# A change to a kernel

A Trainium2 kernel in Tile. Each change is traced through the code before it is run; then its result is given, and at the end why.

## The inputs

From the reference program:

~~~python
D_MODEL = 1024
BATCH = 1
SEQ = 512
DEPTH = 2
HEAD_DIM = 64
GRID_W = 64
Q_BLOCK = 128
ROPE_THETA = 10000.0
NORM_EPS = 1e-6
NEG_INF = -1e30
NUM_BUCKETS = 32
REL_MAX_DISTANCE = 1024
MLA_HEADS = 4
MLA_NOPE_DIM = 64
MLA_ROPE_DIM = 32
MLA_QK_DIM = MLA_NOPE_DIM + MLA_ROPE_DIM
MLA_V_DIM = 64
MLA_Q_RANK = 256
MLA_KV_RANK = 128
DIL_HEADS = 4
DIL_PATTERNS = ((128, 1), (512, 4), (2048, 16))
DIL_BLOCK = max(w // (2 * d) for w, d in DIL_PATTERNS)
GQA_HEADS = 4
GQA_KV_HEADS = 2
GQA_GROUP = GQA_HEADS // GQA_KV_HEADS
AXIAL_DIM = HEAD_DIM // 2
DIFF_HEADS = 4
DIFF_QK_DIM = HEAD_DIM // 2
DIFF_V_DIM = HEAD_DIM
NUM_BIAS_HEADS = DIL_HEADS + DIFF_HEADS
D_MIX = MLA_HEADS * MLA_V_DIM + DIL_HEADS * HEAD_DIM + GQA_HEADS * HEAD_DIM + DIFF_HEADS * DIFF_V_DIM
IN_COLS = sum(IN_SIZES)
N_GROUPS = 4
EXPERTS_PER_GROUP = 4
N_EXPERTS = N_GROUPS * EXPERTS_PER_GROUP
TOP_K = 2
D_FF_EXPERT = 512
kernel_name = 'hybrid_parallel_head_encoder'
~~~

The reference program's inputs, by name, type and shape:

~~~text
x: float32 [1, 512, 1024]
rel_bias: float32 [32, 8]
norm1_g: float32 [2, 1024]
w_in: float32 [2, 1024, 2464]
mla_q_norm_g: float32 [2, 256]
mla_kv_norm_g: float32 [2, 128]
mla_w_uq: float32 [2, 256, 384]
mla_w_ukv: float32 [2, 128, 512]
mla_qk_g: float32 [2, 2, 96]
dil_qk_g: float32 [2, 2, 64]
gqa_qk_g: float32 [2, 2, 64]
diff_qk_g: float32 [2, 2, 32]
diff_lambda: float32 [2, 4, 32]
diff_subln_g: float32 [2, 64]
mix_beta: float32 [2, 1024]
w_out: float32 [2, 1024, 1024]
norm2_g: float32 [2, 1024]
router_group_w: float32 [2, 1024, 4]
router_group_b: float32 [2, 4]
router_expert_w: float32 [2, 1024, 16]
router_expert_b: float32 [2, 16]
expert_w_gate: float32 [2, 16, 1024, 512]
expert_w_up: float32 [2, 16, 1024, 512]
expert_w_down: float32 [2, 16, 512, 1024]
~~~

## The kernel

This version passes the check below. Parts that the changes do not touch are left out, as marked.

~~~python
import math
from contextlib import ExitStack
import numpy as np
import concourse.bass as bass
import concourse.tile as tile
from concourse import mybir
from concourse._compat import with_exitstack
FT = mybir.dt.float32
FR = mybir.dt.float32r
BF = mybir.dt.bfloat16
I32 = mybir.dt.int32
AF = mybir.ActivationFunctionType
OP = mybir.AluOpType
AX = mybir.AxisListType
S = 512
D = 1024
NT = 4
EPS = 1e-6
NE = 16
# ... lines 20 to 31 stand in the diff
@with_exitstack
def hybrid_encoder(ctx: ExitStack, tc: tile.TileContext, I: dict, out: bass.AP, depth=2, dbg=None):
    nc = tc.nc
    V, A, G, PE, SP = nc.vector, nc.scalar, nc.gpsimd, nc.tensor, nc.sync
    cst = ctx.enter_context(tc.tile_pool(name="cst", bufs=1))
    wp = ctx.enter_context(tc.tile_pool(name="wp", bufs=4))
    drm = ctx.enter_context(tc.tile_pool(name="drm", bufs=1, space=bass.MemoryType.DRAM))
    ps = ctx.enter_context(tc.tile_pool(name="ps", bufs=2, space=bass.MemoryType.PSUM))
    ctx.enter_context(tc.manual_schedule())
    x_sb = cst.tile([128, NT, D], FT, name="x_sb")
# ... lines 42 to 45 left out
    iota = cst.tile([128, CAP], FT, name="iota")
    desc = cst.tile([128, 4], FT, name="desc")
    tokf = cst.tile([128, NT + 1], FT, name="tokf")
    tokb = cst.tile([128, NT, 2], BF, name="tokb")
# ... lines 50 to 58 left out
    def bias_steps(pq):
        with tc.tile_pool(name="bias", bufs=1, side="right", reuse_waits="tile") as bp:
# ... lines 61 to 68 left out
                    oh = bp.tile([32, 256], FT, name="oh")
# ... lines 70 to 83 left out
    def rstd(pool, ss, n, inv, name, E=V):
        x = "" if E is V else "g"
        v = pool.tile([128, n], FT, name=name + "v", tag="rsv" + x, bufs=1)
        y = pool.tile([128, n], FT, name=name + "y", tag=name + "y")
        f = pool.tile([128, n], FT, name=name + "f", tag="rsf" + x, bufs=1)
        ti = pool.tile([128, n], I32, name=name + "i", tag="rsi" + x, bufs=1)
        V.tensor_scalar(v, ss, inv, EPS, op0=OP.mult, op1=OP.add)
        V.tensor_scalar(ti, v.bitcast(I32), 1, None, op0=OP.logical_shift_right)
        V.tensor_scalar(y.bitcast(I32), ti, -1, 0x5f3759df, op0=OP.mult, op1=OP.add)
        for _ in range(3):
            if E is V:
                V.scalar_tensor_tensor(f, v, -0.5, y, op0=OP.mult, op1=OP.mult)
                V.tensor_tensor(f, f, y, op=OP.mult)
                V.scalar_tensor_tensor(y, f, 1.5, y, op0=OP.add, op1=OP.mult)
            else:
                E.tensor_tensor(f, y, y, op=OP.mult)
                E.tensor_tensor(f, f, v, op=OP.mult)
                E.tensor_scalar(f, f, -0.5, 1.5, op0=OP.mult, op1=OP.add)
                E.tensor_tensor(y, y, f, op=OP.mult)
        return y
    def split(hi, lo, src, E=V):
        A.activation(hi, src, AF.Copy)
        E.tensor_tensor(lo, src, hi.bitcast(FT), op=OP.subtract)
    class Weights:
        RAW, HL = 3, 6
        def __init__(self):
# ... lines 110 to 129 stand in the diff
                    r = pool.tile([128, 1024], FT, name="raw", bufs=bufs)[:, :k * n]
                elif self.spare and u < self.spare_upto:
                    self.where[u] = r = self.spare.pop(0)
# ... lines 133 to 139 stand in the diff
            while self.done < min(upto, self.loaded) and self.done < self.used + self.HL - self.held:
                u = self.done
                src, k, n, moe = self.spec[u]
                hi = wp.tile([128, 1024], FR, name="hi", bufs=self.HL)[:, :k * n]
                lo = wp.tile([128, 1024], FR, name="lo", bufs=self.HL)[:, :k * n]
                split(hi, lo, self.raw.pop(u), E)
                r = self.where.pop(u)
                if isinstance(r, bass.AP):
                    self.spare.append(r)
                self.hl[u] = (hi.rearrange("p (k n) -> p k n", k=k), lo.rearrange("p (k n) -> p k n", k=k))
                self.done += 1
                self.load(len(self.spec))
# ... lines 152 to 154 left out
        def room(self, n):
            self.held += n
            return [tuple(wp.tile([128, 1024], FR, name=nm, bufs=self.HL) for nm in ("hi", "lo")) for _ in range(n)]
        def free(self, upto):
            for u in range(self.used, upto):
# ... lines 160 to 165 stand in the diff
        us = [W.add(wv[:, k0:k0 + per, c:c + n], per, n, moe)
              for c in range(c0, c0 + parts * n, n) for k0 in range(0, kc, per)]
        wbase[key] = (us, per, n)
    def rows(key):
        us, per, n = wbase[key]
        return [(W.get(u)[0][:, j], W.get(u)[1][:, j]) for u in us for j in range(per)]
    MOE_ORDER = [(e, m) for i in range(NE + 1)
# ... lines 173 to 192 left out
    def mm3(pt, lhs, ws, first=True, last=True):
        n, tot = 0, 3 * len(ws)
        for (lh, ll), (wh, wl) in zip(lhs, ws):
            for a, b in ((lh, wh), (lh, wl), (ll, wh)):
                PE.matmul(pt, a, b, start=first and n == 0, stop=last and n == tot - 1)
                n += 1
    def turn(srcs, tag="tr"):
        pt = ps.tile([128, 512], FT, name="ptr", tag=tag)
        for i, s in enumerate(srcs):
            c = s.shape[-1]
            PE.transpose(pt[:c, i * 128:(i + 1) * 128], s, ident)
        return pt
    LATER = 100.0
    def warm(n):
        if n:
            pw = ps.tile([128, 512], FT, name="pw", tag="mm")
            for _ in range(n):
                PE.matmul(pw[:, :256], tri[:, 0], tri.rearrange("p a b -> p (a b)"), start=True, stop=True)
    class Filler:
        def __init__(self):
            self.q = []
        def add(self, gen):
            self.q.append(gen)
        def pump(self, budget):
            while self.q and budget > 0:
                try:
                    step = next(self.q[0])
                    budget -= 100 if step == 'turn' else step
                except StopIteration:
                    self.q.pop(0)
        def flush_but(self):
            while self.q:
                try:
                    if next(self.q[0]) == 'turn' and len(self.q) == 1:
                        break
                except StopIteration:
                    self.q.pop(0)
        def flush(self):
            self.pump(1e9)
    F = Filler()
    finish_x = None
    h2d = drm.tile([S, D], FT, name="h2d")
    xd = drm.tile([S, D], FT, name="xd")
    posd = drm.tile([2, S, NE], FT, name="posd")
    for layer in range(depth):
        last = layer == depth - 1
        dest = out.rearrange("b t d -> (b t) d") if last else xd
        stream = dest.rearrange("(t p) d -> p t d", p=128)
        lam_init = 0.8 - 0.6 * math.exp(-0.3 * layer)
        lg = cst.tile([128, NT, 20], FT, name="lg")
        moe_units = [u for e, m in MOE_ORDER for u in wbase[layer, e, m][0]]
        cm, cs = ExitStack(), ExitStack()
        with ExitStack() as c2:
            pq = c2.enter_context(tc.tile_pool(name=f"pq{layer}", bufs=1, space=bass.MemoryType.PSUM, reuse_waits="tile"))
# ... lines 247 to 264 stand in the diff
                    gt = gains[nm] = ap_.tile([128, n], FT, name=nm)
                    G.dma_start(gt, _bcast(I[nm][layer]))
                for nm, n in (('mla_qk_g', 96), ('dil_qk_g', 64), ('gqa_qk_g', 64), ('diff_qk_g', 32)):
                    gt = gains[nm] = ap_.tile([128, 2, n], FT, name=nm)
# ... lines 269 to 282 left out
                lt = sm.tile([128, 512], FT, name="sq", bufs=1)[:, :64].rearrange("p (a b) -> p a b", a=2)
# ... lines 284 to 297 left out
                    sq = sm.tile([128, 512], FT, name="sq", bufs=1)
# ... lines 299 to 319 left out
                h = ap_.tile([128, S], FR, name="qkh", bufs=5)
                l = ap_.tile([128, S], FR, name="qkl", bufs=5)
# ... lines 322 to 324 left out
            ring = {}
            def stacked(nm, j):
                if not ring:
                    a, b = ap_.tile([128, 3, S], FR, name="rq", tag="qm"), ap_.tile([128, 3, S], FR, name="rk", tag="km")
                    c, d = (ap_.tile([128, 2, S], FR, name=f"r{i}", tag=i) for i in ("vm", "v1"))
                    ring['qk'] = [c[:, 0], c[:, 1], a[:, 0], a[:, 1], a[:, 2], b[:, 0], d[:, 0], d[:, 1]]
# ... lines 331 to 337 stand in the diff
                def lower():
                    V.tensor_tensor(st[:, :, at:at + 32], src, st[:, :, :32].bitcast(FT), op=OP.subtract)
                def turned():
                    pt = turn([st[:, t].bitcast(FT) for t in range(NT)], "mm")
# ... lines 342 to 344 left out
            QK, TP = {}, {}
# ... lines 346 to 378 left out
            with ExitStack() as c3:
                hp = c3.enter_context(tc.tile_pool(name=f"hp{layer}", bufs=1, side="right", reuse_waits="tile"))
# ... lines 381 to 398 left out
                ss = sm.tile([128, NT], FT, name="ss1")
                rs, hs = {}, {}
                def square(t):
                    j = sm.tile([128, 512], FT, name="sq", bufs=1)
# ... lines 403 to 416 left out
                    pm = ps.tile([128, 512], FT, name="pm", tag="mm")[:, :n]
# ... lines 418 to 439 left out
                            sq = sm.tile([128, 512], FT, name="sq", bufs=1)
# ... lines 441 to 456 left out
                    pm = ps.tile([128, 512], FT, name="pm", tag="mm")
                    mm3(pm[:, :384], [(cT[c][0][:, ts_], cT[c][1][:, ts_]) for c in range(2)], rows((layer, 'uq')))
                    A.activation(qm[:, t].rearrange("p h d -> p (h d)"), pm[:, :384], AF.Copy)
                    pm = ps.tile([128, 512], FT, name="pm", tag="mm")
# ... lines 461 to 578 left out
                for _ in side:
                    pass
                del TP['hp']
            with ExitStack() as c3:
# ... lines 583 to 588 stand in the diff
                    Y[mi] = bp_.tile([128, NT, 256], FT, name="y", bufs=2)
                late = dict(wr=bp_.tile([128, 8, 20], FT, name="wr"), brg=bp_.tile([128, 28], FT, name="br"))
                late['beta'] = bp_.tile([128, D], FT, name="beta")
                new_m(0)
# ... lines 593 to 605 left out
                def beta_steps():
# ... lines 607 to 610 left out
                    yield 0
                class Unit:
                    def __init__(self, t, heads, v, bias, st):
                        self.t, self.heads, self.v, self.bias, self.st = t, heads, v, bias, st
# ... lines 615 to 621 stand in the diff
                            sc = pq.tile([128, S], FT, name="sc", tag="sc", bufs=3)
                            ts_ = slice(t * 128, (t + 1) * 128)
                            if len(qt) == 2:
                                PE.matmul(sc, qt[c][:, ts_], kt[c], start=True, stop=True)
# ... lines 626 to 660 left out
                    def turn(self):
                        pt = turn([self.p[:, k * 128:(k + 1) * 128] for k in range(NT)])
                        self.pT = tp.tile([128, S], FT, name="pT", bufs=2)
                        if self.t in (PTV if len(self.es) == 2 else (1, 3)):
                            V.tensor_copy(self.pT, pt)
                        else:
                            A.activation(self.pT, pt, AF.Copy)
                    def values(self):
# ... lines 669 to 677 stand in the diff
                    def head_out(self):
# ... lines 679 to 684 stand in the diff
                    split(mh[:, c], ml[:, c], pt)
                def finish(mi):
                    y, sl = Y[mi], slice(mi * 256, (mi + 1) * 256)
                    ss_ = sm.tile([128, NT], FT, name="yss")
                    if mi == 2:
                        for t in range(NT):
# ... lines 691 to 699 stand in the diff
                            G.tensor_tensor(sq, y[:, t:t + 2], y[:, t:t + 2], op=OP.mult)
                            yield LATER
                            V.tensor_reduce(ss_[:, t:t + 2], sq, axis=AX.X, op=OP.add)
                        r = rstd(sm, ss_, NT, 1.0 / 256, "yr", G)
# ... lines 704 to 706 left out
                            G.tensor_tensor(y[:, t], y[:, t], late['beta'][:, sl], op=OP.mult)
                            yield LATER
                    if mi:
                        new_m(mi)
                    for c in range(2):
                        yield LATER
# ... lines 713 to 743 stand in the diff
                             for mi in mis for c in range(2)], rows((layer, 'out', mis[0], n)))
                    xs = x_sb[:, t, n * 512:(n + 1) * 512]
                    V.tensor_tensor(xs, xs, pm, op=OP.add)
                def outproj_steps(mis, order):
                    for i, (t, n) in enumerate(order):
                        outproj(mis, t, n)
                        if t == NT - 1:
                            W.free(wbase[layer, 'out', mis[0], n][0][-1] + 1)
# ... lines 752 to 770 stand in the diff
                                           ap=[[1023, 128], [1, 896]]))
                    return T
                TP['load'] = toep
                def part(q, sl):
                    return (q[0][sl], q[1][sl]) if isinstance(q, tuple) else q[sl]
                def ysl(mi, h):
                    if mi not in Y:
                        new_y(mi)
                    return Y[mi][:, :, h * 64:(h + 1) * 64]
# ... lines 780 to 791 stand in the diff
                for k, hd in enumerate(heads):
# ... lines 793 to 803 stand in the diff
                    for hd, j in todo.pop(i, []):
                        f = prepare(hd, j)
                        if f:
# ... lines 807 to 816 left out
                    for u in at(i, 1):
                        u.join()
                    while lows:
# ... lines 820 to 914 stand in the diff
            pq = c2.enter_context(tc.tile_pool(name=f"pr{layer}", bufs=2, space=bass.MemoryType.PSUM, reuse_waits="tile"))
            mp = c2.enter_context(tc.tile_pool(name=f"mo{layer}", bufs=1, side="right", reuse_waits="tile"))
# ... lines 917 to 924 stand in the diff
            B5 = [128, R5, 4]
            lv = lg.rearrange("p t (r e) -> p (t r) e", e=4)
            dsc = desc[:, None, :].to_broadcast(B5)
# ... lines 928 to 955 left out
            pos = mp.tile([128, NT, NE], FT, name="pos")
# ... lines 957 to 964 left out
            parts = mp.tile([128, NT, NE, 5], BF, name="parts")
# ... lines 966 to 981 left out
            def weights():
# ... lines 983 to 987 left out
                V.tensor_tensor(gap, mx2, mx1, op=OP.subtract)
                g4 = sm.tile([128, NT, 4], FT, name="g4")
                V.tensor_tensor(g4, gap.rearrange("p (t r) -> p t r", t=NT)[:, :, 1:], o1[:, :, 0], op=OP.mult)
# ... lines 991 to 996 stand in the diff
                wa = sm.tile([128, NT], FT, name="wa")
                V.tensor_scalar(wa, e2, 1.0, None, op0=OP.add)
                V.reciprocal(wa, wa)
                V.tensor_tensor(wt[:, :, 0], wa, gw, op=OP.mult)
                V.tensor_tensor(wt[:, :, 1], wt[:, :, 0], e2, op=OP.mult)
                first = sm.tile([128, NT, NE], FT, name="first")
                V.tensor_tensor(first, M, E2, op=OP.subtract)
                V.tensor_tensor(first, first, wt[:, :, 0:1].to_broadcast([128, NT, NE]), op=OP.mult)
                V.tensor_tensor(gate, E2, wt[:, :, 1:2].to_broadcast([128, NT, NE]), op=OP.mult)
                V.tensor_tensor(gate, gate, first, op=OP.add)
                in_parts(parts, gate, first)
# ... lines 1008 to 1014 stand in the diff
                def __init__(self, g, hots):
                    self.g, self.hots = g, hots
                def lists(self, parts, rows=True, gates=True):
                    c0, c1 = 0 if rows else 2, 5 if gates else 2
                    pl = pq.tile([128, 8], FT, name="pli", tag="pv")
                    for t in range(NT):
                        PE.matmul(pl[:CAP, c0:c1], self.hots[t], parts(t)[:, c0:c1], start=t == 0, stop=t == NT - 1)
                    if rows:
                        row, ix = sm.tile([128, 1], FT, name="row", bufs=2), sm.tile([128, 1], I32, name="ix", bufs=6)
                        V.tensor_reduce(row[:CAP], pl[:CAP, 0:2], axis=AX.X, op=OP.add)
                        V.tensor_scalar(ix[:CAP], row[:CAP], 8192.0, None, op0=OP.add)
                        self.rows = bass.IndirectOffsetOnAxis(ap=ix[:CAP, 0:1], axis=0)
                    if gates:
                        w = sm.tile([128, 1], FT, name="w", bufs=6)
                        V.tensor_reduce(w[:CAP], pl[:CAP, 2:5], axis=AX.X, op=OP.add)
                        self.w = w[:CAP]
# ... lines 1031 to 1033 left out
                def turn(self):
                    self.xh = sm.tile([128, 8, CAP], FR, name="xh", bufs=2)
                    self.xl = sm.tile([128, 8, CAP], FR, name="xl", bufs=2)
                    for k in range(0, 8, 4):
                        pt = ps.tile([128, 4, CAP], FT, name="ptg", tag="tr")
                        for j in range(4):
                            PE.transpose(pt[:, j], self.g[:CAP, (k + j) * 128:(k + j + 1) * 128], ident[:CAP, :CAP])
                        split(self.xh[:, k:k + 4], self.xl[:, k:k + 4], pt)
# ... lines 1042 to 1081 left out
            def overflow():
# ... lines 1083 to 1090 left out
                with tc.If(rounds > 1):
# ... lines 1092 to 1094 left out
                    with tc.For_i(1, rounds):
                        V.tensor_scalar(off, off, float(CAP), None, op0=OP.add)
                        with tc.For_i(0, NE) as e:
# ... lines 1098 to 1122 left out
                            for n in range(2):
                                for k in range(4):
                                    mm3(x.pd[n], [(x.hh[:, k], x.hl[:, k])],
                                        [weight(Wd[one, k * 128:(k + 1) * 128, n * 512:(n + 1) * 512]
                                                .rearrange("o p n -> (o p) n"))], first=k == 0, last=k == 3)
# ... lines 1128 to 1151 stand in the diff
                for i, u in enumerate(us):
                    W.split(u + 1)
                    end = e == NE - 1 and m != 'g'
                    if m == 'd':
# ... lines 1156 to 1168 left out
                    upto = moe_units[-1] + 1
                    if end and m == 'd' and i > 1:
                        upto += W.RAW
                    W.split(min(u + (AHEAD if end else W.HL), upto), G if (m, i) in GS and not end else V)
                    if m == 'g' and i == TH and e > 0:
# ... lines 1174 to 1183 stand in the diff
                        SP.dma_start(g1, _bcast(I['norm1_g'][layer + 1]))
                    if m == 'u' and i == 0 and e == NE - 1 and not last:
                        pt = ps.tile([128, NT, 128], FT, name="pto", tag="tr")
                        for t in range(NT):
# ... lines 1188 to 1206 left out
                        py = pq.tile([128, 512], FT, name="py", tag="sc", bufs=3)
# ... lines 1208 to 1211 left out
        W.moe_pools, W.spare = [], []
# ... lines 1213 to 1225 left out
    mult = (n <= 64).astype(np.int32) + ((n <= 256) & (n % 4 == 0)) + (n % 16 == 0)
# ... lines 1227 to 1236 left out
    pos = np.arange(S)
# ... lines 1238 to 1266 left out
    outs = []
# ... lines 1268 to 1275 left out
~~~

## The check

Each version is built for the chip and then run in the instruction-level simulator with its race detector on. The run must end, and the outputs must be finite and agree with the reference within bounds. A version can fail by a data race, a semaphore race, a deadlock, NaN or inf, wrong values, a read of memory that it has not written, or a refusal by the build. The simulator fills memory that was never written with NaN and refuses most reads of bytes that still belong to an earlier tile. Tile gives a tile its slot at its first write; tiles of one tag take their slots in the order in which the code first writes them, while other ready work may be reordered; a deadlock over slots is found when the kernel is built.

## Change 1, to the kernel above

~~~diff
--- before.py
+++ after.py
@@ -20,12 +20,18 @@
 FF = 512
 CAP = 96
 ROUNDS = -(-S // CAP)
-MOE_RAW = (17, 6)
+MOE_RAW = (4, 13, 6)
 TH = 2
 AHEAD = 3
 GS = (('d', 0), ('u', 1))
-WARM = (30, 10, 6, 30, 5, 34, 25, 5, 10, 14)
+WARM = (30, 10, 6, 30, 5, 18, 45, 5, 10, 14)
 PTV = (1,3)
+OUTS = (44, 46, 48, 50, 59, 60, 61, 62)
+WAIT2 = 0
+WAITP = 4
+STORES = ((13, 0, 1), (6, 1, 2), (1, 2, 3), (0, 3, 4))
+HOLD = 2
+MIX = "gg" + "dg" * 8 + "gggggg"
 CP = 704
 def _bcast(ap, n=128):
     return bass.AP(tensor=ap.tensor, offset=ap.offset, ap=[[0, n]] + [list(d) for d in ap.ap])
@@ -110,20 +116,20 @@
             self.spec, self.raw, self.hl, self.where = [], {}, {}, {}
             self.loaded = self.done = self.used = 0
             self.moe_pools = []
-            self.held = 0
+            self.held, self.paused = 0, False
             self.spare, self.spare_upto = [], 0
         def add(self, src, k, n, moe=False):
             self.spec.append((src, k, n, moe))
             return len(self.spec) - 1
-        def load(self, upto):
-            while self.loaded < min(upto, len(self.spec)):
+        def load(self, upto, q=SP, spare=False):
+            while self.loaded < min(upto, len(self.spec)) and not self.paused:
                 u = self.loaded
                 src, k, n, moe = self.spec[u]
                 held = list(self.where.values())
                 rooms = [(wp, self.RAW)]
                 if moe:
-                    rooms = self.moe_pools + rooms if self.moe_pools else []
-                free = [(p, n) for p, n in rooms if held.count(p) < n]
+                    rooms = self.moe_pools + rooms
+                free = [(p, n) for p, n in rooms if held.count(p) < n and not spare]
                 if free:
                     pool, bufs = free[0]
                     self.where[u] = pool
@@ -133,7 +139,7 @@
                     r = r[:, :k * n]
                 else:
                     break
-                SP.dma_start(r.rearrange("p (k n) -> p k n", k=k), src)
+                q.dma_start(r.rearrange("p (k n) -> p k n", k=k), src)
                 self.raw[u] = r
                 self.loaded += 1
         def split(self, upto, E=V):
@@ -160,6 +166,7 @@
                 del self.hl[u]
             self.used = upto
     W = Weights()
+    SPL = {1: V, 2: V, 3: G}
     wbase = {}
     def add_piece(key, w, c0, n, kc, per, moe=False, parts=1):
         wv = w.rearrange("(k p) n -> p k n", p=128)
@@ -247,18 +254,18 @@
             sm = cs.enter_context(tc.tile_pool(name=f"sm{layer}", bufs=2, side="right", reuse_waits="tile"))
             c4 = ExitStack()
             ap_ = c4.enter_context(tc.tile_pool(name=f"at{layer}", bufs=1, reuse_waits="tile"))
-            vm = ap_.tile([128, NT, 4, 64], FT, name="vm")
             def outputs(mi, nk, d, tag, vs=None):
                 qk = ap_.tile([128, NT, 256 + nk], FT, name=f"qk{mi}", tag=tag)
                 vs = ap_.tile([128, NT, nk], FT, name=f"v{mi}") if vs is None else vs
                 return (qk, qk[:, :, :256].rearrange("p t (h d) -> p t h d", d=d),
                         qk[:, :, 256:].rearrange("p t (h d) -> p t h d", d=d), vs)
+            oc = outputs(2, 128, 64, "qk2")
+            ca = ap_.tile([128, NT, 512], FT, name="ca", tag="pc")
+            vm = ap_.tile([128, NT, 4, 64], FT, name="vm")
             v1 = ap_.tile([128, NT, 256], FT, name="v1")
-            oc = outputs(2, 128, 64, "qk2")
             qm = ap_.tile([128, NT, 4, 96], FT, name="qm")
             km = ap_.tile([128, NT, 4, 96], FT, name="km")
             ob = outputs(1, 256, 64, "qk1", v1)
-            ca = ap_.tile([128, NT, 512], FT, name="ca", tag="pc")
             gains = {}
             def load_gains():
                 for nm, n in (('mla_q_norm_g', 256), ('mla_kv_norm_g', 128)):
@@ -331,7 +338,10 @@
                     ring['st'] = [b[:, i, :NT * 96].rearrange("p (t c) -> p t c", c=96) for i in (1, 2)]
                 src = O[3][1 if nm == 'qd' else 2][:, :, j]
                 st = ring['st'][0 if nm == 'qd' else 1]
-                q = ring['qk'][j % 4 * 2 + (nm == 'kd')]
+                if j < 6:
+                    q = ring['qk'][j % 4 * 2 + (nm == 'kd')]
+                else:
+                    q = ap_.tile([128, S], FR, name="qkh" if nm == 'qd' else "qkl", bufs=5)
                 at, step = (32, 64) if nm == 'qd' else (64, 32)
                 A.activation(bass.AP(tensor=st.tensor, offset=st.offset, ap=[list(st.ap[0]), [96, NT], [step, 2], [1, 32]]),
                              src[:, :, None].to_broadcast([128, NT, 2, 32]), AF.Copy)
@@ -583,6 +593,10 @@
                 bp_ = c3.enter_context(tc.tile_pool(name=f"bp{layer}", bufs=1, side="right", reuse_waits="tile"))
                 Y, mTs = {}, {}
                 def new_m(mi):
+                    if mi == 3:
+                        m = ap_.tile([128, 2, 2, S], FR, name="m3", tag="pc")
+                        mTs[mi] = (m[:, 0], m[:, 1])
+                        return
                     ml, mh = (bp_.tile([128, 2, S], FR, name=nm, bufs=2) for nm in ("ml", "mh"))
                     mTs[mi] = (mh, ml)
                 def new_y(mi):
@@ -615,7 +629,7 @@
                     def scores(self):
                         t = self.t
                         if t == 0:
-                            self.st['den'] = sm.tile([128, NT], FT, name="den", bufs=5)
+                            self.st['den'] = self.st['room']()
                         qt, kt = self.heads()
                         self.es = []
                         for c in range(len(qt)):
@@ -669,9 +683,9 @@
                         t, st = self.t, self.st
                         if t == 0:
                             if 'pv' not in TP:
-                                TP['pv'] = [pq.tile([128, 2, NT, 64], FT, name="pv", tag="pv"), 0]
-                            TP['pv'][1] ^= 1
-                            st['pv'] = TP['pv'][0][:, TP['pv'][1]]
+                                TP['pv'], TP['halves'] = pq.tile([128, 2, NT, 64], FT, name="pv", tag="pv"), [0, 1]
+                            st['half'] = TP['halves'].pop(0)
+                            st['pv'] = TP['pv'][:, st['half']]
                         for k in range(NT):
                             PE.matmul(st['pv'][:, t], self.pT[:, k * 128:(k + 1) * 128], self.v(k),
                                       start=k == 0, stop=k == NT - 1)
@@ -679,6 +693,7 @@
                         den, y, st = self.st['den'], self.st['y'](), self.st
                         V.reciprocal(den, den)
                         V.tensor_tensor(y, st['pv'], den[:, :, None].to_broadcast([128, NT, 64]), op=OP.mult)
+                        TP['halves'].append(st['half'])
                 def turn_m(mi, c, tag="mm"):
                     mh, ml = mTs[mi]
                     pt = turn([Y[mi][:, t, c * 128:(c + 1) * 128] for t in range(NT)], tag)
@@ -691,9 +706,12 @@
                             sq = sm.tile([128, 512], FT, name="sq", bufs=1)
                             A.activation(sq[:, :256], y[:, t], AF.Square, accum_out=ss_[:, t:t + 1])
                         yield LATER
-                        r = rstd(sm, ss_, NT, 1.0 / 256, "yr")
+                        r = rstd(sm, ss_, NT, 1.0 / 256, "yr", G)
+                        yield LATER
                         for t in range(NT):
                             V.scalar_tensor_tensor(y[:, t], y[:, t], r[:, t:t + 1], late['beta'][:, sl], op0=OP.mult, op1=OP.mult)
+                        for _ in range(WAIT2):
+                            yield LATER
                     else:
                         for t in range(0, NT, 2):
                             sq = sm.tile([128, 512], FT, name="sq", bufs=1).rearrange("p (t d) -> p t d", t=2)
@@ -713,31 +731,109 @@
                         turn_m(mi, c)
                     if dbg and layer == 0 and 'mixed' in dbg:
                         SP.dma_start(dbg['mixed'][:, sl].rearrange("(t p) c -> p t c", p=128), y)
-                def finish_pair(pr):
-                    E = V if pr == 1 else G
-                    sl = slice(768 + pr * 128, 768 + (pr + 1) * 128)
-                    y = Y[3][:, :, pr * 128:(pr + 1) * 128]
+                def finish_pair():
+                    sl = slice(768, 896)
+                    y = Y[3][:, :, :128]
                     yv = y.rearrange("p t (h d) -> p t h d", h=2)
-                    B8 = [128, NT, 2, 64]
                     sq = sm.tile([128, 512], FT, name="sq", bufs=1).rearrange("p (t h d) -> p t h d", t=NT, h=2)
                     ss_ = sm.tile([128, NT, 2], FT, name="yss")
-                    E.tensor_tensor(sq, yv, yv, op=OP.mult)
-                    if E is G:
+                    G.tensor_tensor(sq, yv, yv, op=OP.mult)
+                    yield LATER
+                    V.tensor_reduce(ss_, sq, axis=AX.X, op=OP.add)
+                    r = rstd(sm, ss_.rearrange("p t h -> p (t h)"), NT * 2, 1.0 / 64, "yr", G)
+                    rv = r.rearrange("p (t h) -> p t h", t=NT)
+                    G.tensor_tensor(yv, yv, rv[:, :, :, None].to_broadcast([128, NT, 2, 64]), op=OP.mult)
+                    G.tensor_tensor(y, y, late['beta'][:, None, sl].to_broadcast([128, NT, 128]), op=OP.mult)
+                    for _ in range(WAITP):
                         yield LATER
-                    V.tensor_reduce(ss_, sq, axis=AX.X, op=OP.add)
-                    r = rstd(sm, ss_.rearrange("p t h -> p (t h)"), NT * 2, 1.0 / 64, "yr", E)
-                    rv = r.rearrange("p (t h) -> p t h", t=NT)
-                    E.tensor_tensor(yv, yv, rv[:, :, :, None].to_broadcast(B8), op=OP.mult)
-                    E.tensor_tensor(y, y, late['beta'][:, None, sl].to_broadcast([128, NT, 128]), op=OP.mult)
-                    if E is G:
-                        yield LATER
-                        yield LATER
-                    if pr == 0:
-                        new_m(3)
-                    yield 'turn'
-                    turn_m(3, pr, "tr" if pr else "mm")
-                    if dbg and layer == 0 and 'mixed' in dbg:
-                        SP.dma_start(dbg['mixed'][:, sl].rearrange("(t p) c -> p t c", p=128), y)
+                    new_m(3)
+                    turn_m(3, 0, "tr")
+                def last_pair(t, sts):
+                    sl, ts_ = slice(896, 1024), slice(t * 128, (t + 1) * 128)
+                    y, d = Y[3][:, t, 128:], den2[:, :, t]
+                    V.reciprocal(d, d)
+                    ss_ = sm.tile([128, 2], FT, name="yss")
+                    sq = sm.tile([128, 512], FT, name="sq", bufs=1)
+                    for j, st in enumerate(sts):
+                        V.tensor_scalar(y[:, j * 64:(j + 1) * 64], st['pv'][:, t], den2[:, j, t:t + 1], None, op0=OP.mult)
+                    for j in range(2):
+                        A.activation(sq[:, :64], y[:, j * 64:(j + 1) * 64], AF.Square, accum_out=ss_[:, j:j + 1])
+                    yield
+                    E = V if t == NT - 1 else G
+                    r = rstd(sm, ss_, 2, 1.0 / 64, "yr", E)
+                    if E is V:
+                        for j in range(2):
+                            yj = y[:, j * 64:(j + 1) * 64]
+                            V.scalar_tensor_tensor(yj, yj, r[:, j:j + 1], late['beta'][:, 896 + j * 64:960 + j * 64],
+                                                   op0=OP.mult, op1=OP.mult)
+                    else:
+                        yv = y.rearrange("p (h d) -> p h d", h=2)
+                        G.tensor_tensor(yv, yv, r[:, :, None].to_broadcast([128, 2, 64]), op=OP.mult)
+                        G.tensor_tensor(y, y, late['beta'][:, sl], op=OP.mult)
+                    yield
+                    if t == NT - 1 and dbg and layer == 0 and 'mixed' in dbg:
+                        SP.dma_start(dbg['mixed'][:, 768:].rearrange("(t p) c -> p t c", p=128), Y[3])
+                    mh, ml = mTs[3]
+                    pt = turn([y])
+                    split(mh[:, 1, ts_], ml[:, 1, ts_], pt[:, :128])
+                    yield
+                    close_out(t)
+                    A.activation(sq2().bitcast(BF), x_sb[:, t], AF.Square, accum_out=ss2[:, t:t + 1])
+                    yield
+                    turn_x(t)
+                    if t < NT - 1:
+                        open_out(t + 1)
+                    r = rstd(sm, ss2[:, t:t + 1], 1, 1.0 / D, "r2", E)
+                    yield
+                    logits(t, r)
+                    normed(t, r)
+                def sq2():
+                    return sm.tile([128, 512], FT, name="sq", bufs=1)
+                ss2 = sm.tile([128, NT], FT, name="ss1")
+                den2 = sm.tile([128, 2, NT], FT, name="den2", bufs=1)
+                opened = []
+                def open_out(t):
+                    ts_ = slice(t * 128, (t + 1) * 128)
+                    for n in range(2):
+                        pm = ps.tile([128, 512], FT, name="pm", tag="mm")
+                        mm3(pm, [(mTs[2][0][:, c, ts_], mTs[2][1][:, c, ts_]) for c in range(2)],
+                            rows((layer, 'out', 2, n)), last=False)
+                        opened.append(pm)
+                    if t == NT - 1:
+                        W.free(wbase[layer, 'out', 2, 1][0][-1] + 1)
+                def close_out(t):
+                    ts_ = slice(t * 128, (t + 1) * 128)
+                    for n in range(2):
+                        pm = opened.pop(0)
+                        mm3(pm, [(mTs[3][0][:, c, ts_], mTs[3][1][:, c, ts_]) for c in range(2)],
+                            rows((layer, 'out', 3, n)), first=False)
+                        xs = x_sb[:, t, n * 512:(n + 1) * 512]
+                        V.tensor_tensor(xs, xs, pm, op=OP.add)
+                    if t == NT - 1:
+                        W.free(wbase[layer, 'out', 3, 1][0][-1] + 1)
+                def open_steps():
+                    open_out(0)
+                    yield 0.7
+                def turn_x(t):
+                    for k in range(0, 8, 4):
+                        pt = turn([x_sb[:, t, (k + j) * 128:(k + j + 1) * 128] for j in range(4)])
+                        A.activation(late['xT'][t % 2][:, k:k + 4], pt.rearrange("p (a b) -> p a b", b=128), AF.Copy)
+                def logits(t, r):
+                    pl = ps.tile([128, 512], FT, name="pl", tag="tr")[:, :20]
+                    for k in range(8):
+                        PE.matmul(pl, late['xT'][t % 2][:, k], late['wr'][:, k], start=k == 0, stop=k == 7)
+                    V.scalar_tensor_tensor(lg[:, t], pl, r, late['brg'][:, :20], op0=OP.mult, op1=OP.add)
+                def normed(t, r):
+                    h2, g2 = late['h2'][t % 2], late['g2']
+                    if t < NT - 1:
+                        V.scalar_tensor_tensor(h2, x_sb[:, t], r, g2, op0=OP.mult, op1=OP.mult)
+                    else:
+                        for sl in (slice(0, 512), slice(512, 1024)):
+                            A.activation(h2[:, sl], x_sb[:, t, sl], AF.Copy, scale=r)
+                            G.tensor_tensor(h2[:, sl], h2[:, sl], g2[:, sl], op=OP.mult)
+                    G.dma_start(h2d[t * 128:(t + 1) * 128], h2)
+                    if t < NT - 1:
+                        G.dma_start(stream[:, t], x_sb[:, t])
                 def outproj(mis, t, n):
                     pm = ps.tile([128, 512], FT, name="pm", tag="mm")
                     mm3(pm, [(mTs[mi][0][:, c, t * 128:(t + 1) * 128], mTs[mi][1][:, c, t * 128:(t + 1) * 128])
@@ -752,19 +848,6 @@
                         W.split(W.done + 1, G)
                         yield 0.7
                 NT_N = [(t, n) for n in range(2) for t in range(NT)]
-                def outproj_part(parts, t, n, tag="mm"):
-                    if tag == "sc":
-                        pm = pq.tile([128, 512], FT, name="sc", tag="sc", bufs=3)
-                    else:
-                        pm = ps.tile([128, 512], FT, name="pm", tag="mm")
-                    mm3(pm, [(mTs[mi][0][:, c, t * 128:(t + 1) * 128], mTs[mi][1][:, c, t * 128:(t + 1) * 128])
-                             for mi, c in parts], [rows((layer, 'out', mi, n))[c] for mi, c in parts])
-                    xs = x_sb[:, t, n * 512:(n + 1) * 512]
-                    V.tensor_tensor(xs, xs, pm, op=OP.add)
-                def out_late():
-                    for i, (t, n) in enumerate(NT_N):
-                        outproj_part([(2, 0), (2, 1), (3, 0)], t, n, "mm" if i % 5 < 2 else "sc")
-                        yield
                 def toep(h):
                     T = tp.tile([128, 896], FT, name="toep", bufs=2)
                     SP.dma_start(T, bass.AP(tensor=brep.tensor, offset=brep.offset + h * 128 * 1024 + 128,
@@ -780,12 +863,20 @@
                 units = []
                 for mi, h, prep, comps, v in heads:
                     st = dict(y=lambda mi=mi, h=h: ysl(mi, h))
+                    if mi == 3 and h > 1:
+                        st['room'] = lambda h=h: den2[:, h - 2]
+                    else:
+                        st['room'] = lambda: sm.tile([128, NT], FT, name="den", bufs=5)
                     def hfn(comps=comps):
                         return ([part(QK[q, i], sl) for q, k, i, j, sl in comps],
                                 [part(QK[k, j], sl) for q, k, i, j, sl in comps])
                     for t in range(NT):
                         units.append(Unit(t, hfn, v, (lambda mi=mi, h=h: TP[mi, h]) if mi in (1, 3) else None, st))
-                order = list(range(36)) + [48 + i // 2 if i % 2 == 0 else 36 + i // 2 for i in range(24)] + list(range(60, 64))
+                order = list(range(32))
+                g, d = list(range(32, 48)), list(range(48, 56))
+                for c in MIX:
+                    order.append((g if c == 'g' else d).pop(0))
+                order += [u for t in range(NT) for u in (56 + t, 60 + t)]
                 place = {u: i for i, u in enumerate(order)}
                 seq = [units[u] for u in order]
                 todo = {}
@@ -793,11 +884,11 @@
                     first, m = place[k * NT], len(hd[2])
                     for j in range(max(m, 1)):
                         if k:
-                            todo.setdefault(first - 6 + j if hd[0] == 3 else first - 3 + j, []).append((hd, j))
+                            todo.setdefault(first - (9 if hd[:2] == (3, 2) else 6) + j if hd[0] == 3 else first - 3 + j, []).append((hd, j))
                 def at(i, depth):
                     return [seq[j] for j in (i - depth - 1, i - depth) if 0 <= j < n and i == j + depth + (j >= 32 and depth > 1)]
                 n = len(seq)
-                F2, outs, turns, lows = Filler(), out_late(), {}, []
+                F2, F3, turns, lows, pairs = Filler(), Filler(), {}, [], []
                 for i in range(n + 4):
                     for f in turns.pop(i, []):
                         f()
@@ -820,95 +911,56 @@
                         lows.pop()()
                     for u in at(i, 3):
                         u.values()
-                        if u.t == NT - 1:
+                        mi, h = divmod(units.index(u) // NT, 4)
+                        if mi == 3 and h > 1:
+                            if h == 3:
+                                pairs.append(last_pair(u.t, (units[56].st, u.st)))
+                        elif u.t == NT - 1:
                             u.head_out()
-                            mi, h = divmod(units.index(u) // NT, 4)
                             if mi == 3:
-                                if h % 2:
-                                    F2.add(finish_pair(h // 2))
+                                if h == 1:
+                                    F2.add(finish_pair())
                             elif h == 3:
                                 F.add(finish(mi))
                                 if mi == 1:
-                                    F.add(outproj_steps([0, 1], NT_N))
-                    if i % 4 == 3:
+                                    F3.add(outproj_steps([0, 1], NT_N))
+                                elif mi == 2:
+                                    F.add(open_steps())
+                    if i % 4 == 3 or i > 56:
                         W.split(W.done + 1, G)
                     if i == 10:
                         late_loads()
+                    if i == 56:
+                        (g2, xt), = W.room(1)
+                        late['g2'] = g2.bitcast(FT)
+                        G.dma_start(late['g2'], _bcast(I['norm2_g'][layer]))
+                    if i == 64:
+                        late['h2'] = [bp_.tile([128, D], FT, name="h2", tag=nm, bufs=2) for nm in ("mh", "ml")]
+                        late['xT'] = [bp_.tile([128, 8, 128], FT, name="xT", tag="y", bufs=2),
+                                      xt.bitcast(FT).rearrange("p (k c) -> p k c", k=8)]
                     if i > 2:
                         F.pump(0.6)
-                        if i < n + 3:
-                            F2.pump(0.6)
-                    if i >= n + 2:
-                        F.flush()
-                        next(outs)
-                F2.flush_but()
-                for _ in outs:
-                    pass
-                W.free(wbase[layer, 'out', 2, 1][0][-1] + 1)
-                warm(WARM[3])
-                F2.flush()
+                        F2.pump(0.6)
+                        if i in OUTS and i > 43:
+                            F3.pump(0.6)
+                    for f in pairs:
+                        next(f, None)
+                W.paused = True
+                for i in range(5):
+                    for f in pairs:
+                        next(f, None)
+                    if i in SPL:
+                        W.split(W.done + 1, SPL[i])
+                W.held, W.paused = 0, False
                 c5.close()
                 c4.close()
                 for i, n_ in enumerate(MOE_RAW):
                     W.moe_pools.append((cm.enter_context(tc.tile_pool(name=f"w{i}{layer}", bufs=1, reuse_waits="tile")), n_))
-                w2 = W.moe_pools[0][0]
+                W.moe_pools.append(W.moe_pools.pop(0))
+                W.load(W.loaded + sum(MOE_RAW[1:]) + 1)
+                W.spare, W.spare_upto = [x_sb[:, t] for t in range(2)], moe_units[-1] - 20
+                W.load(W.loaded + 2, spare=True)
                 W.load(moe_units[-1] + 1)
-                ss = sm.tile([128, NT], FT, name="ss1")
-                wr, br = late['wr'], late['brg'][:, :20]
-                g2 = bp_.tile([128, D], FT, name="g2", tag="beta")
-                G.dma_start(g2, _bcast(I['norm2_g'][layer]))
-                xT = [bp_.tile([128, 8, 128], FT, name=f"xT{i}", tag="y", bufs=2) for i in range(2)]
-                def last_share(t):
-                    for n_ in range(2):
-                        outproj_part([(3, 1)], t, n_)
-                    j = sm.tile([128, 512], FT, name="sq", bufs=1)
-                    A.activation(j.bitcast(BF), x_sb[:, t], AF.Square, accum_out=ss[:, t:t + 1])
-                    SP.dma_start(stream[:, t], x_sb[:, t])
-                def factors(t):
-                    r = rstd(sm, ss[:, t:t + 2], 2, 1.0 / D, "r2")
-                    return {t: r[:, 0:1], t + 1: r[:, 1:2]}
-                def turn_x(t):
-                    for k in range(0, 8, 4):
-                        pt = turn([x_sb[:, t, (k + j) * 128:(k + j + 1) * 128] for j in range(4)])
-                        A.activation(xT[t % 2][:, k:k + 4], pt.rearrange("p (a b) -> p a b", b=128), AF.Copy)
-                def normed(t, r):
-                    rows_ = h2d[t * 128:(t + 1) * 128]
-                    h2 = bp_.tile([128, D], FT, name="h2", tag=("mh", "ml")[t % 2], bufs=2)
-                    if t > 1:
-                        V.scalar_tensor_tensor(h2, x_sb[:, t], r, g2, op0=OP.mult, op1=OP.mult)
-                        SP.dma_start(rows_, h2)
-                    else:
-                        A.activation(h2, x_sb[:, t], AF.Copy, scale=r)
-                        G.tensor_tensor(h2, h2, g2, op=OP.mult)
-                        G.dma_start(rows_, h2)
-                def logits(t, r):
-                    pl = pq.tile([128, 20], FT, name="pl", tag="pv")
-                    for k in range(8):
-                        PE.matmul(pl, xT[t % 2][:, k], wr[:, k], start=k == 0, stop=k == 7)
-                    V.scalar_tensor_tensor(lg[:, t], pl, r, br, op0=OP.mult, op1=OP.add)
-                last_share(0)
-                last_share(1)
-                turn_x(0)
-                last_share(2)
-                r = factors(0)
-                turn_x(1)
-                normed(0, r[0])
-                logits(0, r[0])
-                last_share(3)
-                W.free(wbase[layer, 'out', 3, 1][0][-1] + 1)
-                turn_x(2)
-                r.update(factors(2))
-                normed(1, r[1])
-                warm(WARM[7])
-                logits(1, r[1])
-                turn_x(3)
-                normed(2, r[2])
-                warm(WARM[8])
-                logits(2, r[2])
-                normed(3, r[3])
-                W.split(W.done + 2, G)
-                warm(WARM[8])
-                logits(3, r[3])
         if dbg and layer == 0 and 'x1' in dbg:
             SP.dma_start(dbg['x1'].rearrange("(t p) c -> p t c", p=128), x_sb)
         with ExitStack() as c2:
@@ -917,8 +969,7 @@
             sm = c2.enter_context(tc.tile_pool(name=f"ms{layer}", bufs=1, side="right", reuse_waits="tile"))
             xg = [mp.tile([128, D], FT, name="xg"), x_sb[:, NT - 1]]
             G.memset(xg[0], 0.0)
-            W.spare, W.spare_upto = [x_sb[:, t] for t in range(NT - 1)], moe_units[-1] - 20
-            W.load(len(W.spec))
+            W.spare.append(x_sb[:, NT - 2])
             if dbg and layer == 0 and 'lg' in dbg:
                 SP.dma_start(dbg['lg'].rearrange("(t p) c -> p t c", p=128), lg)
             R5 = NT * 5
@@ -991,6 +1042,7 @@
                 e2 = sm.tile([128, NT], FT, name="e2")
                 V.tensor_reduce(e2, g4, axis=AX.X, op=OP.add)
                 A.activation(e2, e2, AF.Exp)
+                W.load(len(W.spec), A)
                 gw = sm.tile([128, NT], FT, name="gw")
                 V.tensor_reduce(gw, ge, axis=AX.X, op=OP.add)
                 V.reciprocal(gw, gw)
@@ -1008,7 +1060,7 @@
                 if dbg and layer == 0 and 'wt' in dbg:
                     SP.dma_start(dbg['wt'].rearrange("(t p) c -> p t c", p=128), wt)
             def one_hot(p):
-                ohe = sm.tile([128, CAP], BF, name="ohe", bufs=8)
+                ohe = sm.tile([128, CAP], BF, name="ohe", bufs=NT)
                 V.tensor_scalar(ohe, iota, p, None, op0=OP.is_equal)
                 return ohe
             class Expert:
@@ -1128,24 +1180,28 @@
                             x.store()
             X = {}
             def hots(e):
-                X[e] = [one_hot(pos[:, t, e:e + 1]) for t in range(NT)]
+                oh = sm.tile([128, NT, CAP], BF, name="oh", bufs=2)
+                V.tensor_tensor(oh, iota[:, None].to_broadcast([128, NT, CAP]),
+                                pos[:, :, e, None].to_broadcast([128, NT, CAP]), op=OP.is_equal)
+                X[e] = [oh[:, t] for t in range(NT)]
             def start(e):
                 X[e] = Expert(xg[e % 2], X[e])
-                X[e].lists(lambda t: parts[:, t, e], gates=e > 0)
+                X[e].lists(lambda t: parts[:, t, e] if e else tokb[:, t], gates=e > 0)
                 X[e].gather()
             hots(0)
             start(0)
+            G.dma_start(stream[:, NT - 1], x_sb[:, NT - 1])
+            W.split(W.done + 2, G)
             hots(1)
             count_rounds()
             weights()
-            X[0].lists(lambda t: parts[:, t, 0], rows=False)
             warm(WARM[6])
-            overflow()
-            W.split(W.done + 1)
-            warm(WARM[4])
             X[0].turn()
             W.split(W.done + 1)
+            X[0].lists(lambda t: parts[:, t, 0], rows=False)
             start(1)
+            W.split(W.done + 1)
+            overflow()
             W.split(W.done + 2)
             for e, m in MOE_ORDER:
                 us = wbase[layer, e, m][0]
@@ -1174,10 +1230,9 @@
                         X[e - 1].turn_hidden()
                     if m == 'u' and i == 1 and e + 1 < NE:
                         X[e + 1].turn()
-                    if (m, i) in (('u', 0), ('u', 2)) or e == 0 and (m, i) in (('g', 0), ('g', 2)):
-                        s = e + (3 if m == 'u' else 2)
-                        if s < NE:
-                            (start if i else hots)(s)
+                    for s, todo in ((e + 3, (('u', 0), ('u', 2))),) + (((2, (('g', 2), ('u', 0))),) if e == 0 else ()):
+                        if (m, i) in todo and s < NE:
+                            (start if (m, i) == todo[1] else hots)(s)
                     if m == 'g' and i == 0 and e == NE - 1 and not last:
                         (place, g1), = W.room(1)
                         g1 = g1.bitcast(FT)
~~~

### Trace

1. The diff in order.
   - Constants: `MOE_RAW` becomes three pools (4+13+6 = 23, as 17+6). New are `OUTS`, `WAIT2 = 0`, `WAITP = 4`, `MIX`; `STORES` and `HOLD` are not read by any printed line.
   - `Weights`: `paused`, a queue argument, `spare=`. MoE units may now use the three `raw` slots of `wp`.
   - `ap_` tiles are declared in another order.
   - `stacked`: j of 6 and 7 take `qkh`/`qkl` tiles.
   - `new_m(3)` takes tag `pc`. `den2` and `TP['halves']` appear.
   - `finish` for mi 2 moves `rstd` to G. `finish_pair` serves pair 0 and `last_pair` pair 1.
   - `open_out`/`close_out` hold two `mm` banks. `logits` moves to tag `tr`.
   - The unit order changes and outproj moves to `F3`. `W.room(1)` is taken at i = 56; h2 and xT are taken at 64.
   - The tail pools, spares, hots, start and stream stores are re-ordered.

2. Order. `MIX` has 2+8+6 = 16 g and 8 d. After 0..31 come g32, g33, d48, g34, d49, and so on up to g47 at place 55. Then 56, 60, 57, 61, ..., 63 fill places 56 to 63. That is 64 units, each used once.

3. Do the two `pv` halves run out? Head 8 spans places 32–37, head 12 34–40, head 9 39–45, head 13 42–48, head 10 47–51, head 11 52–55, heads 14 and 15 56–63. At each `pop(0)` at most one other head is open, and `TP['halves'].append(st['half'])` has run for the one before. Heads 14 and 15 then hold both. Both halves share one 2 KiB bank, but each unit's four matmuls run from `start` to `stop` without another group between them. The Trainium skill's PSUM page says `first_mm` clears bits, not data, so finished sums survive. Closed.

4. `m3` is 2·2·512·4 = 8192 bytes; `ca` is 4·512·4 = 8192 bytes. The tag's size does not grow. `den2[:, :, t]` is a [128, 2] read, written by units 56+t and 60+t before `last_pair(t)` is queued at the h = 3 unit. Closed.

5. When does `finish(2)` run? `at(i, 3)` needs i = j + 4 for j ≥ 32. Head 11's last unit is at place 55, so it is added at i = 59. Each `LATER` uses up one pump.
   - i = 59: the squares.
   - i = 60: `r = rstd(sm, ss_, NT, 1.0 / 256, "yr", G)`.
   - i = 61: V writes y, then `new_m(2)`.
   - i = 62: `turn_m(2, 0)`.
   - i = 63: `turn_m(2, 1)`, then `open_out(0)` in the same pump, since StopIteration costs no budget.

6. When does `F3` run? It is added at i = 34. Its eight pumps are i = 44, 46, 48, 50 (n = 0) and 59, 60, 61, 62 (n = 1). Does `open_out` starve it of `mm` banks? The last outproj is at 62 and `open_out(0)` at 63, so no.
   At i = 62 `F.pump` precedes `F3.pump`, so `turn_m(2, 0)` precedes outproj (3, 1) on PE. The new `mh` reuses a slot of `mTs[0]`, still to be read by that outproj. A waits for PE there, but PE's outproj need not wait for A's write: `pt` takes one `mm` slot and `pm` the other, released by V's add of i = 61. By itself this closes no cycle.

7. Now the weight slots. `hi` and `lo` have `HL` = 6 slots. Attention's out pieces, from `rows` zipped with two or four chunks of [128, 512] in units of 1024 columns, are two units for each of ('out', 0, 0) and ('out', 0, 1). Call the first one U. `split` allows `self.done < self.used + self.HL - self.held`.
   With nothing held, the splits at i = 3, 7, ..., 43 bring `done` to U + 6. At i = 50 outproj (3, 0) frees to U + 2 and the step's own `W.split(W.done + 1, G)` makes U + 7. At i = 51, `i % 4 == 3` makes U + 8. At i = 55 the limit U + 2 + 6 is met. Six `hi` tiles, U+2 to U+7, are therefore live at i = 56.

8. At i = 56: `(g2, xt), = W.room(1)`, then `G.dma_start(late['g2'], ...)`. `room` only adds to `held` and declares tiles; it does not check that a slot is free. The DMA is the first write of a seventh `hi` tile. Its slot must come from U+2 or U+3, both of which serve n = 1, whose last reader is outproj (3, 1) at i = 62.
   `W.free` at 62 is Python bookkeeping; the slot opens when those PE matmuls have run. The `lo` tile `xt` is first written at `turn_x(1)`, much later, and gives no trouble.

9. Does anything before outproj (3, 1) need G? `tc.manual_schedule()` is in force and keeps G's instructions in their written order, so G's later work sits behind this DMA.
   - At i = 60 `rstd(..., G)` puts `E.tensor_tensor(f, y, y)` and the rest on G, behind the g2 DMA.
   - At i = 61 V's `scalar_tensor_tensor(y[:, t], y[:, t], r[:, t:t + 1], ...)` needs r.
   - At i = 62 PE's transposes in `turn_m(2, 0)` need y, and they stand on PE ahead of outproj (3, 1).
   - Outproj (3, 1) is what releases the slot that the g2 DMA waits for.
   
   The cycle is G DMA (56) → PE outproj (62) → PE transpose (62) → V scale (61) → G rstd (60) → G DMA (56). Before the change `rstd` for mi 2 ran on V, and g2 was loaded into the `beta` tag after the loop, so neither edge existed.

10. Could the cycle be avoided? If `held` were already 1 or more during attention, five or fewer slots would be taken and the DMA would start. The places that would set `held` so early, if any, are left out; the printed calls of `room` are the one at i = 56 and the g1 one of the last expert. `HOLD = 2` is never applied to `W.held`. PE work could also be pulled ahead of the transposes, but `tc.manual_schedule()` is in force and what it permits is not printed.

11. The remaining places.
    - `finish_pair` is added at i = 52 and has its G work issued by 53; four `WAITP` yields follow, and at 57 `new_m(3)` and `turn_m(3, 0, "tr")` need only PE, A and V.
    - `last_pair(0)` starts when unit 60 (place 57) is at i = 61, and its `close_out` comes at its fourth `next`, i = 64, after `open_out(0)` at 63. `late['h2']` and `late['xT']` are set at 64, before `turn_x(0)` at 65.
    - The `spare` loads into `x_sb[:, 0:2]` follow the stream DMAs that read those rows, a tracked dependency.
    - `stream[:, NT - 1]` is stored before `start(1)` gathers into `x_sb[:, 3]`.
    - In `hots`, `oh` is [128, 4, 96] in BF with two slots: e = 2's is written in the first expert's 'g', after `start(0)` and `start(1)` read theirs. Closed.

12. Weighing. The slot cycle of step 9 is met first and rests mostly on printed lines; the piece list and the value of `held` are among what is not printed. The slot order in step 6 tightens the same place. Everything else traced closes. The forecast is a deadlock over the `hi` slots, found at the build, with doubt left by the unseen `held` and by the scheduler's freedom.

Verdict before the run: it deadlocks (chance of passing: 40 in 100).

### Result

The version deadlocked.

~~~text
DeadlockException: Deadlock detected!
Tile raw_3505 (needed by I-3506, InstDMACopy from kernel.py::142) is waiting for a slot of tag 'raw' (without tag= or offset=, a tile's tag is its name) of pool 'wp' (bufs=3); all of that tag's slots are held by raw_1649, raw_3022, raw_3058.
Tile hi_3228 (needed by I-3230, InstDMACopy from kernel.py::936) is waiting for a slot of tag 'hi' (without tag= or offset=, a tile's tag is its name) of pool 'wp' (bufs=6); all of that tag's slots are held by hi_1436, hi_1472, hi_1536, hi_1645, hi_3018, hi_3054.
If the tiles on a line above must be live at the same time, raise bufs= for their tag or give some of them another tag.
  line 1326, in kernel: with _tile.TileContext(nc) as tc:
~~~

## Trying a fix

Step 9 found this cycle: hi_3228 is the g2 tile, and its six holders are step 7's units. raw_3505 waits behind G's stalled splits. The repair issues g2's DMA at i = 64, after outproj (3, 1), and keeps the reservation at 56.

~~~diff
--- before.py
+++ after.py
@@ -934,6 +934,6 @@
                         (g2, xt), = W.room(1)
                         late['g2'] = g2.bitcast(FT)
+                    if i == 64:
                         G.dma_start(late['g2'], _bcast(I['norm2_g'][layer]))
-                    if i == 64:
                         late['h2'] = [bp_.tile([128, D], FT, name="h2", tag=nm, bufs=2) for nm in ("mh", "ml")]
                         late['xT'] = [bp_.tile([128, 8, 128], FT, name="xT", tag="y", bufs=2),
~~~

The i = 62 outproj releases two slots. Because held stays 1, only one further split takes a slot; g2 gets the other without blocking rstd or the transposes. normed(0) reads g2 at i = 66, after the load. No space is added. The remaining risk is a fault in the tail or in left-out filler steps that this deadlock hid, but the printed order there closes. Chance of passing: 77 in 100.

The patched version passed the check.

The run bears out the forecast: the patched version passed the check, though it was not run on a chip. The patch cures the fault: G waits for the slot only after the work that releases it is queued. It gives up the early issue at i = 56. Moving the "yr" `rstd` for mi 2 back to V would also cut the printed chain, but it undoes that line and was not run.

## Why change 1 failed

A tile gets its slot at its first write, and the rule in the message is that it waits until a slot of its tag is released. `W.room(1)` only counts and declares, so the reservation limits later splits and evicts nothing already live. If no slot is free at that write and the engine's order is fixed, as by `tc.manual_schedule()` here, nothing behind the write on its own queue may be needed for the release.

On a chip. The build stops while the instructions are being ordered, so no program exists and nothing reaches a chip.

The trace in hindsight. The forecast of a deadlock was right, and by the real cause. Steps 7 to 9 decided it: four of the holders' ids are low and two are later, which fits units split early and two more after the release at i = 50. Recounting step 5's pumps 59 to 63 gives the same numbers.

The first result settles step 10's doubt: no slot had been kept free for g2, and scheduling freedom did not break the wait. Step 7's two units for each n rest partly on the left-out piece list. The message does not name the queue chain of step 9. The pass of the patched version, which moves only the DMA, shows that the DMA's place on G closed the cycle; that the `rstd` of i = 60 is the link is read from the printed code. The message also names a wait for a `raw` slot, which the trace left out; it went away with the same move. Step 1 is wrong on one point that did not decide the result: MoE units could use the `raw` slots of `wp` before the change too, once `moe_pools` was filled, and the change drops that condition.

To carry over. When a change reserves a slot by a counter, count the live tiles of that tag at the new tile's first write. If no slot is free there and the order is fixed, as under `tc.manual_schedule()`, check that the reader which releases the next one does not depend on work behind that write on the same queue, whether the write is a DMA or a computation.
